# A change to a kernel

A Trainium2 kernel in raw Bass. Each change is traced through the code before it is run; then its result is given, and at the end why.

## The inputs

From the reference program:

~~~python
D_MODEL = 1024
BATCH = 1
SEQ = 512
DEPTH = 1
GRID_W = 64
CTX_LEN = 256
MIX_WIDTH = D_MODEL // 2
HEAD_DIM = 64
GQA_HEADS = MIX_WIDTH // HEAD_DIM
GQA_KV_HEADS = GQA_HEADS // 4
NA_HEADS = MIX_WIDTH // HEAD_DIM
NA_WIN_ROWS = 8
NA_WIN_COLS = 16
FOURIER_WIDTH = MIX_WIDTH
FOURIER_GROUPS = 4
FOURIER_GROUP_DIM = FOURIER_WIDTH // FOURIER_GROUPS
CONV_WIDTH = MIX_WIDTH
CONV_KERNEL = 31
N_BRANCHES = 4
N_EXPERTS = 16
N_EXPERT_GROUPS = 4
EXPERTS_PER_GROUP = N_EXPERTS // N_EXPERT_GROUPS
TOP_K = 2
EXPERT_FF = D_MODEL // 2
Q_BLOCK = 128
ROPE_THETA = 10000.0
EPS = 1e-6
ATTN_SCALE = HEAD_DIM ** -0.5
GQA_Q_WIDTH = GQA_HEADS * HEAD_DIM
GQA_KV_WIDTH = GQA_KV_HEADS * HEAD_DIM
NA_WIDTH = NA_HEADS * HEAD_DIM
PROJ_SIZES = (GQA_Q_WIDTH, GQA_KV_WIDTH, GQA_KV_WIDTH, NA_WIDTH, NA_WIDTH, NA_WIDTH,
              FOURIER_WIDTH, 2 * CONV_WIDTH, N_BRANCHES * D_MODEL)
PROJ_SPLITS = tuple(int(v) for v in np.cumsum(PROJ_SIZES)[:-1])
DEPTH_2 = 2
RET_HEADS = 4
def setup_inputs(seed=0):
    out = dict(first_inputs(seed))
    for name, value in second_inputs(seed + 1).items():
        if name != "x":
            out[name + "_2"] = value
    return out
def setup_inputs(seed=0):
    import zlib
    import numpy as np
    out = dict(_drawn_inputs(seed))
    spreads = {}
    factors = {'norm1_g': 3.274,
     'q_norm_g': 8.0,
     'k_norm_g': 8.0,
     'na_rpb': 8.0,
     'conv_b': 3.572,
     'conv_norm_g': 5.69,
     'attn_norm_w_2': 2.677,
     'ret_norm_w_2': 6.888,
     'dsa_kv_norm_w_2': 8.0,
     'final_norm_w_2': 2.669}
    for name, (base, spread) in spreads.items():
        noise = np.random.default_rng([zlib.crc32(name.encode()), seed]).standard_normal(out[name].shape)
        drawn = base * np.exp(spread * noise) if base else spread * noise
        out[name] = jnp.asarray(drawn.astype(out[name].dtype))
    for name, factor in factors.items():
        out[name] = (out[name] * factor).astype(out[name].dtype)
    return out
~~~

## The kernel

This version passes the check below. Parts that the changes do not touch are left out, as marked.

~~~python
from contextlib import ExitStack
import concourse.bass as bass
from concourse import mybir
import numpy as np
F32 = mybir.dt.float32
F32R = mybir.dt.float32r
I32 = mybir.dt.int32
ALU = mybir.AluOpType
ACT = mybir.ActivationFunctionType
AX = mybir.AxisListType
P = 128
D = 1024
S = 512
C = 256
HD = 64
NK = D // P
NT = S // P
NC = C // P
UN = 512
UK = UN // P
# ... lines 21 to 27 stand in the diff
FF = 4096
NHEADS = 16
KEYS = S + C
# ... lines 31 to 33 left out
WIN = 127
# ... lines 35 to 42 left out
V_BMOD, V_N1, V_N2, V_ATT, V_MLP, V_CB, V_CG, V_C, V_CC, V_ALL = 0, 48, 56, 64, 80, 96, 100, 104, 112, 120
# ... lines 44 to 47 left out
    def at(self, name, k=1):
# ... lines 49 to 53 left out
    def next(self, name, k=1):
        v = self.at(name, k)
        self.skip(name, k)
        return v
    def skip(self, name, k=1):
        self.n[name] = self.n.get(name, 0) + k
# ... lines 60 to 62 left out
        before = dict(self.n)
# ... lines 64 to 74 left out
        self.nc, self.ctx = nc, ctx
# ... lines 76 to 91 left out
def program(nc, t, out, turns, only_first=False):
    ctx = ExitStack()
    with ctx:
        def sb(name, shape, dt=F32):
            return ctx.enter_context(nc.sbuf_tensor(name, shape, dt))
        def flat(ap):
            return ap.rearrange("p a b -> p (a b)")
        sems = Sems(nc, ctx)
        X = sb("X", [P, NT, D])
        BIG = sb("BIG", [P, NT * D])
        hH, hL = sb("hH", [P, NK, S], F32R), sb("hL", [P, NK, S], F32R)
        aH, aL = sb("aH", [P, UK, S], F32R), sb("aL", [P, UK, S], F32R)
        W = [sb(f"W{i}", [P, UK, UN]) for i in range(2)]
        WH = [sb(f"WH{i}", [P, UK, UN], F32R) for i in range(2)]
        WL = [sb(f"WL{i}", [P, UK, UN], F32R) for i in range(2)]
        ST = [sb(f"ST{i}", [P, UK, S]) for i in range(2)]
        G = sb("G", [P, NK, S])
        Z = sb("Z", [P, 4, S + 2 * PADT])
        F = sb("F", [P, 2, 512])
        AT = sb("AT", [P, 3 * KEYS])
        QS = [sb(f"QS{i}", [P, S]) for i in range(2)]
        KS = [sb(f"KS{i}", [P, KEYS]) for i in range(2)]
        VS = [sb(f"VS{i}", [P, KEYS // P, HD]) for i in range(2)]
        ES = [sb(f"ES{i}", [P, 14, 64]) for i in range(2)]
        VT = sb("VT", [P, V_ALL])
        MODP = sb("MODP", [P, 52, 2])
        MOD = MODP[:, 4:52, :]
        CF = sb("CF", [P, 2, NK, 2])
# ... lines 120 to 122 left out
        IDN = sb("IDN", [P, P])
        MSK = sb("MSK", [P, 64])
        CM = sb("CM", [P, P])
        RNW = sb("RNW", [P, 256])
        RB = sb("RB", [P, NEXP])
        WR2 = sb("WR2", [P, NK, 2 * NEXP], F32R)
        WRH, WRL = WR2[:, :, 0:NEXP], WR2[:, :, NEXP:2 * NEXP]
        GATE = sb("GATE", [P, NT, NEXP])
        SM = sb("SM", [P, 4, 32])
        MXA, MXB, NM, DEN, RD = (sb(n, [P, 2]) for n in ("MXA", "MXB", "NM", "DEN", "RD"))
# ... lines 133 to 136 left out
        BKP = ctx.enter_context(nc.psum_tensor("BKP", [P, 2048], F32))
        BK = [BKP[:, i * 512:(i + 1) * 512] for i in range(4)]
        SC = ctx.enter_context(nc.psum_tensor("SCP", [P, 1024], F32))
        TP = ctx.enter_context(nc.psum_tensor("TPP", [P, 1024], F32))
        OB = [BK[0][:, 0:HD], BK[1][:, 0:HD]]
        OT = [BK[0][s * HD:(s + 1) * HD, :] for s in range(2)]
        SCS = [SC[:, :], BKP[:, 1024:2048]]
# ... lines 144 to 148 left out
        rpb_d = nc.dram_tensor("rpb_scratch", (8 * 15, 64, WIN), F32).ap()
        h2_d = nc.dram_tensor("h2_scratch", (S, D), F32).ap()
        yk_d = nc.dram_tensor("yk_scratch", (2 * S, D), F32).ap()
        XN = BIG[:].rearrange("p (t d) -> p t d", t=NT)
        BV = BIG[:].rearrange("p (k s) -> p k s", k=NK)
        cH = flat(aH[:]).rearrange("p (k s) -> p k s", k=NK)
        cL = flat(aL[:]).rearrange("p (k s) -> p k s", k=NK)
        CTX = [flat(ST[i][:])[:, 0:D] for i in range(2)]
        CTN = flat(G[:])[:, 0:2 * D].rearrange("p (t d) -> p t d", t=2)
# ... lines 158 to 164 left out
        SB = [AT[:, 2 * KEYS:3 * KEYS], flat(W[1][:, 2:4, :])[:, 0:KEYS]]
# ... lines 166 to 168 left out
        DENS, RDS = (F[:, 1, c * 8:c * 8 + 8].rearrange("p (s t) -> p s t", s=2) for c in range(2))
        TINY = F[:, 1, 16:17]
        RDW = [AT[:, c:c + 256].rearrange("p (t s c) -> p t s c", t=2, s=2) for c in (512, 1280)]
        WO2 = [BK[3], SC[:, 512:1024]]
        WOR = [ST[0][:], ST[1][:], G[:, 4:8, :], G[:, 0:4, :]]
        WOH = [[aH[:], aL[:], aH[:], WH[l][:]] for l in range(2)]
        WOL = [[WL[l][:], WL[1 - l][:], WL[l][:], aL[:]] for l in range(2)]
        TB = [TP[:, 0:512], TP[:, 512:1024], SC[:, 0:512], SC[:, 512:1024]]
        YF = F[:, 0, :]
# ... lines 178 to 184 stand in the diff
        CWR = F[0:NTAP, 1, :]
        WR = Z[:, 0, 0:NK * NEXP].rearrange("p (k e) -> p k e", k=NK)
        RPB = Z[0:120, 1, 0:WIN]
        RC = flat(ES[1][:])[:, 0:256].rearrange("p (t d) -> p t d", t=NT)
        RS = flat(ES[1][:])[:, 256:512].rearrange("p (t d) -> p t d", t=NT)
        GQ, GK = flat(ES[1][:])[:, 512:576], flat(ES[1][:])[:, 576:640]
        KNW = flat(ES[1][:])[:, 512:640]
        ONE = AT[:, 1024:1152]
        CVM, CVR, CVW = AT[:, 0:512], AT[:, 512:1024], AT[:, 1152:1664]
# ... lines 194 to 202 left out
        CU, CT = G[:, 0:4, :], G[:, 4:8, :]
# ... lines 204 to 211 left out
        IX = [SEL[:, tt, 0:(tt + 1) * P] for tt in range(NT)]
# ... lines 213 to 228 left out
        YT = [XN[:, 2 + b, :] for b in range(2)]
# ... lines 230 to 245 left out
        BANKS = [f"bank_free{j}" for j in range(4)]
        @block.sync
        def _(sp):
            T = Tally(sp, turns, "sp", {})
            slot = [0]
            def unit(src, n=UN, paused=False):
                s = slot[0]
                slot[0] ^= 1
                sp.wait_ge(sems["w_lo"], T.next("w_lo"))
                if paused:
                    sp.sem_inc(sems["paused"], 1)
                sp.dma_start(W[s][:, :, 0:n], src.rearrange("(k p) n -> p k n", p=P)).then_inc(sems[f"w_landed{s}"], 16)
            def blk(w, col, n=UN, paused=False):
                for r in range(2):
                    unit(w[r * UN:(r + 1) * UN, bass.ds(col, n)], n, paused)
            def load(dst, src, name):
                sp.dma_start(dst, src).then_inc(sems[name], 16)
            def row(ap, n):
                return ap.rearrange("(o n) -> o n", o=1).to_broadcast([P, n])
# ... lines 265 to 275 left out
            load(VR[V_CC:V_ALL, :], rows(t["c_ctx"]), "vec_landed")
# ... lines 277 to 329 stand in the diff
            def next_gates(u, col):
                sp.wait_ge(sems["side_lo"], T.next("side_lo", 4))
                sp.sem_inc(sems["paused"], 1)
                gate_unit(u, col)
# ... lines 334 to 408 left out
            def mixed_heads(wo):
# ... lines 410 to 447 left out
                sp.wait_ge(sems["head_o"], T.next("head_o", 2))
# ... lines 449 to 454 stand in the diff
            def na_bias(h, s):
                for rr in range(2):
                    src = bass.AP(rpb_d.tensor, h * (15 * 64 * WIN) + ((1 - rr) * 64 * WIN + 63),
# ... lines 458 to 557 left out
            pool.memset(RPB, 0.0).then_inc(sems["rpb_zero"], 1)
# ... lines 559 to 637 left out
        def _(pe):
# ... lines 639 to 662 left out
                    mm.then_inc(sems["gemm_done"], 4 // nj)
# ... lines 664 to 668 left out
            def blk(act, form, n=UN, nj=4, ready=None):
                unit(act, 0, form, n, True, False, nj, ready)
                unit(act, 4, form, n, False, True, nj, ready)
            def turn(name, src, nt, nk):
                for k in range(nk):
                    if k >= 2:
                        pe.wait_ge(sems[name + "_free"], T.next(name + "_free"))
                    for i in range(nt):
                        c0 = (k % 2) * 512 + i * P
                        mm = pe.transpose(TP[:, c0:c0 + P], src(i, k), IDN[:])
                    mm.then_inc(sems[name + "_tr"], 1)
                pe.wait_ge(sems[name + "_free"], T.next(name + "_free", min(2, nk)))
            def normed_blk():
# ... lines 682 to 684 left out
                    mm.then_inc(sems["norm_tr"], 1)
                def rest(j):
                    if j == 0:
                        for k in range(4, NK):
                            turned(k)
                pe.wait_ge(sems["norm_xn"], T.next("norm_xn", NT))
# ... lines 691 to 694 left out
            cols_of = lambda v: (lambda i, k: v[:, i, k * P:(k + 1) * P])
# ... lines 696 to 702 left out
            def mod_column(i):
                pe.wait_ge(sems["bank_free0"], T.next("bank_free0"))
                pe.wait_ge(sems["mod_out"], i)
                for j in range(4):
# ... lines 707 to 714 stand in the diff
                    pe.wait_ge(sems["bank_free0"], T.at("bank_free0"))
                for k in range(UK):
                    for wp in (WH, WL):
# ... lines 718 to 723 left out
            mod_column(NMOD - 1)
            T.skip("bank_free0", -1)
# ... lines 726 to 735 stand in the diff
            blk(h, "T", ready="norm_lo")
# ... lines 737 to 741 left out
            pe.wait_ge(sems["tm_ready"], T.next("tm_ready"))
# ... lines 743 to 748 stand in the diff
                for part in range(2):
                    for k in range(4):
                        mm = pe.matmul(SC[:, part * 512:(part + 1) * 512], TM[:, k, g * P:(g + 1) * P],
# ... lines 752 to 756 left out
                for part in range(2):
                    mm = pe.matmul(TP[:, 0:512], DG[:, part * P:(part + 1) * P], F[:, part, :],
                                   start=part == 0, stop=part == 1)
# ... lines 760 to 766 stand in the diff
                if n % 4 == 0:
# ... lines 768 to 776 left out
            def attend(count, loads, keys, PTB, read, beside=None):
                chunks = lambda n: range(0, keys(n % NT), 512)
                def scores(n):
# ... lines 780 to 783 left out
                    for c0 in range(0, nk, 512):
                        c1 = min(nk, c0 + 512)
                        dst = SCS[n % 2][:, c0:c1]
                        pe.matmul(dst, QX[s][:, tt * P:(tt + 1) * P], KX[s][:, c0:c1], start=True, stop=False,
                                  skip_group_check=True)
                        mm = pe.matmul(dst, QX[s][:, tt * P:(tt + 1) * P], KL[s][:, c0:c1], start=False, stop=True,
                                       skip_group_check=True)
# ... lines 791 to 877 left out
                    mm.then_inc(sems["norm_tr"], 1)
# ... lines 879 to 896 left out
                        pe.wait_ge(sems["norm_lo"], T.next("norm_lo", 2))
# ... lines 898 to 968 left out
            pe.wait_ge(sems["norm_xn"], T.next("norm_xn", NT))
            pe.wait_ge(sems["bc_gb"], T.next("bc_gb"))
            pe.wait_ge(sems["wr_lo"], T.next("wr_lo"))
            def routed(k):
                pe.wait_ge(sems["norm_lo"], T.next("norm_lo"))
# ... lines 974 to 980 left out
                    pe.wait_ge(sems["norm_free"], T.next("norm_free"))
# ... lines 982 to 984 left out
                mm.then_inc(sems["norm_tr"], 1)
                if k >= 2:
                    routed(k - 2)
            pe.wait_ge(sems["norm_free"], T.next("norm_free", 2))
# ... lines 989 to 1038 left out
                    mm.then_inc(sems["gemm_done"], 4)
# ... lines 1040 to 1074 left out
                    def go(j):
                        index()
                        if j == 3 and IXTURNS[u] == 5:
                            index()
# ... lines 1079 to 1156 left out
        def _(act):
# ... lines 1158 to 1160 left out
            def hi(raw=None):
                s = slot[0]
                slot[0] ^= 1
                act.wait_ge(sems[f"w_landed{s}"], T.next(f"w_landed{s}", 16))
                act.wait_ge(sems["gemm_done"], T.next("gemm_done:w", 4))
                act.activation(WH[s][:], W[s][:] if raw is None else raw, ACT.Copy).then_inc(sems["w_hi"], 1)
            def unit(evac=None, more=True):
                if more:
                    hi()
                T.skip("gemm_done:out", 4)
                if evac is not None:
                    T.skip("gemm_done:out", -4)
                    evac()
                    T.skip("gemm_done:out", 4)
            def blk(evac=None, more=True):
                unit()
                unit(evac, more)
                for b in BANKS:
                    T.skip(b)
            def out(j, nj=4):
                act.wait_ge(sems["gemm_done"], T.at("gemm_done:out", (j + 1) * (4 // nj)))
            def copies(dst, cols=UN, nj=4, ready=None, each=None):
                def go():
                    for j in range(nj):
                        out(j, nj)
                        if each:
                            each(j)
                        act.activation(dst(j), BK[j][:, 0:cols], ACT.Copy).then_inc(sems[BANKS[j]], 1)
                    for j in range(nj, 4):
                        act.sem_inc(sems[BANKS[j]], 1)
                    if ready:
                        act.wait_ge(sems[BANKS[nj - 1]], T.at(BANKS[nj - 1]))
                        act.sem_inc(sems[ready], 1)
                return go
# ... lines 1195 to 1201 left out
            def sink(name, nk, dst, w=S):
                for k in range(nk):
                    act.wait_ge(sems[name + "_tr"], T.next(name + "_tr"))
                    act.activation(dst(k), TP[:, (k % 2) * 512:(k % 2) * 512 + w], ACT.Copy).then_inc(
                        sems[name + "_free"], 1)
                act.wait_ge(sems[name + "_free"], T.next(name + "_free", nk))
            def split(name, nk, dst, w=S):
                T.skip(name + "_tr", nk)
# ... lines 1210 to 1215 stand in the diff
                    act.activation(dst[:, k, :], TB[k % 4], ACT.Copy, scale=scale(k)).then_inc(sems["norm_hi"], 1)
            def half_square(i, hf, ready):
                act.wait_ge(sems[ready], T.next(ready))
                cols = slice(hf * UN, (hf + 1) * UN)
                act.activation(XN[:, i, cols], X[:, i, cols], ACT.Square, scale=1.0 / 32,
                               accum_out=SM[:, hf, i:i + 1]).then_inc(sems["norm_ss"], 1)
            def tile_square(i, ready):
                act.wait_ge(sems[ready], T.next(ready))
                for hf in range(2):
                    cols = slice(hf * UN, (hf + 1) * UN)
                    act.activation(XN[:, i, cols], X[:, i, cols], ACT.Square, scale=1.0 / 32,
                                   accum_out=SM[:, hf, i:i + 1]).then_inc(sems["norm_ss"], 1)
            def squares(name, src, nt, ready=None):
                for i in range(nt):
                    if ready:
                        act.wait_ge(sems[ready], T.next(ready))
                    act.activation((CTN if nt == NC else XN)[:, i, :], src(i), ACT.Square, accum_out=SM[:, 0, i:i + 1]).then_inc(
                        sems[name + "_ss"], 1)
                    act.wait_ge(sems[name + "_ss"], T.next(name + "_ss"))
# ... lines 1235 to 1262 stand in the diff
                norms_in(i)
                for m in (2 * i + 2, 2 * i + 3):
                    if m < 2 * NMOD:
# ... lines 1266 to 1269 left out
                T.skip("bank_free0")
# ... lines 1271 to 1281 stand in the diff
                act.activation(vt[:, 0:nt, :], TM[:, 0:nt, P:256], ACT.Copy).then_inc(sems["act_self"], 1)
# ... lines 1283 to 1292 left out
            act.sem_inc(sems["st_filled1"], 1)
# ... lines 1294 to 1373 left out
            def mixed_attention(l):
# ... lines 1375 to 1387 left out
                        act.wait_ge(sems["norm_tr"], T.next("norm_tr"))
                        act.activation(hH[:, n - 2, :], WO2[n - 2], ACT.Copy).then_inc(sems["norm_hi"], 1)
# ... lines 1390 to 1395 left out
                        act.wait_ge(sems[["side_landed0", "side_landed1", "side_back0", "side_back1"][u]], T.next(["side_landed0", "side_landed1", "side_back0", "side_back1"][u], 16))
# ... lines 1397 to 1419 left out
                    body(i, i == 0, i == 5)
# ... lines 1421 to 1426 stand in the diff
            attend(8, lambda tt: KEYS, True, PTB_1, gates, True)
            hi(G[:, 4:8, :])
            def skip_banks():
                for b in BANKS:
                    T.skip(b)
# ... lines 1432 to 1441 left out
                act.activation(GWS[hb], GWS[hb], ACT.Sigmoid).then_inc(sems["act_ready"], 1)
# ... lines 1443 to 1464 left out
                act.activation(hH[:, k, :], BV[:, k, :], ACT.Copy).then_inc(sems["norm_hi"], 1)
# ... lines 1466 to 1492 left out
                        act.wait_ge(sems["gemm_done"], free + 4)
                    if m > 2:
                        act.wait_ge(sems["gemm_done"], done + 4 * (m - 2))
# ... lines 1496 to 1502 left out
                    act.wait_ge(sems["gemm_done"], done + 4 * (UNIT_AT[n + 1, 5] + 1))
# ... lines 1504 to 1523 left out
                        act.wait_ge(sems["gemm_done"], done + 4 * (UNIT_AT[n, 3] + 1))
# ... lines 1525 to 1531 left out
                act.activation(XN[:, i, :], XN[:, i, :], ACT.Copy, scale=GW[:, i, 0:1]).then_inc(sems["act_ready"], 1)
# ... lines 1533 to 1537 left out
                    sems["norm_ss"], 1)
                if i + 2 < NT:
                    weighted(i + 2)
                act.wait_ge(sems["norm_ss"], T.next("norm_ss"))
                act.wait_ge(sems["x4"], T.next("x4"))
                act.activation(Y2[:, i, :], XN[:, i, :], ACT.Square, scale=1.0 / 32, accum_out=SM[:, 1, i:i + 1]).then_inc(
                    sems["norm_ss"], 1)
                T.skip("norm_ss")
            act.wait_ge(sems["norm_rd"], T.next("norm_rd"))
            for i in (2, 3):
                act.activation(X[:, i, :], XN[:, i, :], ACT.Copy, scale=SM[:, 2, i:i + 1]).then_inc(sems["act_ready"], 1)
# ... lines 1549 to 1560 left out
                    def go(j):
                        relu()
                        if j == 3 and IXTURNS[u] == 5:
                            relu()
# ... lines 1565 to 1581 left out
                    act.sem_inc(sems["st_filled1"], 1)
# ... lines 1583 to 1590 left out
                    def go():
                        for j in range(4):
                            indexed(u)(j)
# ... lines 1594 to 1673 left out
        def _(v):
# ... lines 1675 to 1678 left out
            link_sem = "dve_self"
            def link(ins):
                ins.then_inc(sems[link_sem], 1)
                v.wait_ge(sems[link_sem], T.next(link_sem))
            def lo(raw=None):
                s = slot[0]
                slot[0] ^= 1
                v.wait_ge(sems["w_hi"], T.next("w_hi"))
                v.tensor_tensor(WL[s][:], W[s][:] if raw is None else raw, WH[s][:].bitcast(F32), ALU.subtract).then_inc(
                    sems["w_lo"], 1)
                T.skip("w_lo")
            def unit(evac=None, more=True):
                if more:
                    lo()
                if evac is not None:
                    evac()
                T.skip("gemm_done:out", 4)
            def blk(evac=None, more=True):
                unit()
                unit(evac, more)
                skip_banks()
            def skip_banks():
                for b in BANKS:
                    T.skip(b)
            def out(j):
                v.wait_ge(sems["gemm_done"], T.at("gemm_done:out", j + 1))
# ... lines 1705 to 1715 left out
            def normed(name, src, dst, nt):
                stats(src, name, nt, D)
# ... lines 1718 to 1729 stand in the diff
                    src = TP[:, (k % 2) * 512:(k % 2) * 512 + w]
                    if scale is None:
                        ins = v.tensor_copy(F[:, k % 2, 0:w], src)
                    elif bias is None:
                        ins = v.tensor_scalar(F[:, k % 2, 0:w], src, scale(k), None, ALU.mult)
                    else:
                        ins = v.tensor_scalar(F[:, k % 2, 0:w], src, scale(k), bias(k), ALU.mult, ALU.add)
# ... lines 1737 to 1744 stand in the diff
                link(v.tensor_scalar(m, SM[:, 0, i:i + 1], SM[:, 1, i:i + 1], EPS, ALU.add, ALU.add))
                v.tensor_scalar(half, m, -0.5, None, ALU.mult)
# ... lines 1747 to 1751 left out
            def tile_norm(i, count):
                y = root(i, "norm", count)
                v.tensor_scalar(XN[:, i, :], X[:, i, :], y, None, ALU.mult).then_inc(sems["norm_xn"], 1)
                T.skip("norm_xn")
            def split_direct(nk, H, L, scale):
                for k in range(nk):
                    v.wait_ge(sems["norm_hi"], T.next("norm_hi"))
                    v.scalar_tensor_tensor(L[:, k, :], TB[k % 4], scale(k), H[:, k, :].bitcast(F32), ALU.mult,
                                           ALU.subtract).then_inc(sems["norm_lo"], 1)
                T.skip("norm_tr", nk)
                v.wait_ge(sems["norm_lo"], T.next("norm_lo", nk))
# ... lines 1763 to 1782 left out
            v.sem_inc(sems["gemm_done"], 8)
# ... lines 1784 to 1788 left out
            for m in range(2):
                ins = v.tensor_copy(CF[:, 1, :, m], TP[:, V_C + 8 * m:V_C + 8 * m + 8])
# ... lines 1791 to 1793 left out
            link(v.tensor_tensor(CF[:, 0, :, :], CF[:, 0, :, :], CF[:, 1, :, :], ALU.mult))
            v.sem_inc(sems["cs_val"], 1)
# ... lines 1796 to 1820 stand in the diff
                norms_in(i)
                for m in (2 * i + 2, 2 * i + 3):
                    if m < 2 * NMOD:
                        mod_lo(m)
                v.wait_ge(sems["mod_col"], T.next("mod_col"))
# ... lines 1826 to 1846 stand in the diff
            unit()
            skip_banks()
# ... lines 1849 to 1851 left out
            v.wait_ge(sems["tm_in"], T.next("tm_in"))
# ... lines 1853 to 1860 stand in the diff
                    v.tensor_tensor(Z[:, j, PADT:PADT + S], BK[j], CT[:, j, :], ALU.mult).then_inc(sems[BANKS[j]], 1)
                v.wait_ge(sems[BANKS[3]], T.at(BANKS[3]))
            v.wait_ge(sems["rpb_stored"], T.at("rpb_stored", 16 * 8))
            link(v.memset(Z[:], 0.0))
            blk(conv_in, False)
            def attend(count, keys, bias, put_out, load_incs, other=None, beside=None):
                def remainders(s):
# ... lines 1868 to 1871 left out
                    v.tensor_tensor(KL[s][:, 0:nk], KS[s][:, 0:nk], KX[s][:, 0:nk].bitcast(F32),
                                    ALU.subtract).then_inc(sems["head_lo"], 1)
                def top(n, bias):
# ... lines 1875 to 1879 left out
                    if bias is None:
                        ins = v.tensor_reduce(NM[:, c:c + 1], SCS[c][:, 0:nk], AX.X, ALU.max, negate=True)
                    else:
                        v.sem_inc(sems["paused"], 1)
                        ins = bias(n // NT, n % NT, SCS[c], SB[c], NM[:, c:c + 1])
# ... lines 1885 to 1929 left out
                def go(i, s):
                    v.tensor_copy(ST[b][s * HD:(s + 1) * HD, bass.ds(i, 1), :].rearrange("p a q -> p (a q)"),
                                  OT[s]).then_inc(sems["head_oe"], 1)
# ... lines 1933 to 1940 left out
                def go(i, n):
                    if n < 4 or j0 == 0 or not (isinstance(i, int) and i == 3):
                        gate_lo(1 - n // 4, n % 4)
                    if isinstance(i, int) and i * 2 * NT + n == NTAP:
                        return
                    at = n if isinstance(i, int) and i == 0 else i * (2 * NT) + n
                    for j in (j0, j0 + 1):
                        x, w = Z[:, j, bass.ds(at, S)], CW[:, j, bass.ds(at, 1)]
                        if isinstance(i, int) and i == 0 and n == 0:
                            ins = v.tensor_scalar(CU[:, j, :], x, w, None, ALU.mult)
                        else:
                            ins = v.scalar_tensor_tensor(CU[:, j, :], x, w, CU[:, j, :], ALU.mult, ALU.add)
                    link(ins)
# ... lines 1954 to 1997 left out
                        v.wait_ge(sems["norm_hi"], T.next("norm_hi"))
                        v.tensor_tensor(hL[:, n - 2, :], WO2[n - 2], hH[:, n - 2, :].bitcast(F32), ALU.subtract).then_inc(
                            sems["norm_lo"], 1)
# ... lines 2001 to 2094 left out
                def go():
                    v.wait_ge(sems["act_ready"], 2 * i + hb + 1)
                    for j in range(4):
                        dst = BV[:, hb * 4 + j, :] if i == 0 else F[:, j % 2, :]
                        out(j)
                        v.tensor_tensor(dst, BK[j], GTS[hb][:, j, :], ALU.mult).then_inc(sems[BANKS[j]], 1)
                        if i:
                            v.wait_ge(sems[BANKS[j]], T.at(BANKS[j]))
                            link(v.tensor_tensor(BV[:, hb * 4 + j, :], BV[:, hb * 4 + j, :], F[:, j % 2, :], ALU.add))
                    v.wait_ge(sems[BANKS[3]], T.at(BANKS[3]))
                    v.sem_inc(sems["side_used"], 1)
# ... lines 2106 to 2130 left out
                v.wait_ge(sems["norm_hi"], T.next("norm_hi"))
                v.tensor_tensor(hL[:, k, :], BV[:, k, :], hH[:, k, :].bitcast(F32), ALU.subtract).then_inc(sems["norm_lo"], 1)
# ... lines 2133 to 2138 left out
            v.wait_ge(sems["x_landed"], 16 * 2 * NT)
# ... lines 2140 to 2159 left out
                def go():
                    for j in range(4):
                        xs = X[:, j, hb * UN:(hb + 1) * UN]
                        out(j)
                        v.tensor_tensor(F[:, j % 2, :], BK[j], GB[:, hb * UN:(hb + 1) * UN], ALU.mult).then_inc(
                            sems[BANKS[j]], 1)
                        v.wait_ge(sems[BANKS[j]], T.at(BANKS[j]))
                        link(v.tensor_tensor(xs, xs, F[:, j % 2, :], ALU.add))
                        v.sem_inc(sems["x2"], 1)
                        if hb and j:
                            tile_norm(j - 1, 5 if j == 1 else 1)
                    if hb:
                        tile_norm(3, 1)
# ... lines 2173 to 2176 left out
            v.wait_ge(sems["norm_lo"], T.next("norm_lo", NK))
            v.wait_ge(sems["norm_xn"], T.at("norm_xn", 0))
# ... lines 2179 to 2286 left out
                def rest(j):
                    v.wait_ge(sems["hid_hi"], T.next("hid_hi"))
                    v.tensor_tensor(aL[:, j, :], F[:, j % 2, :], aH[:, j, :].bitcast(F32), ALU.subtract).then_inc(
                        sems["hid_lo"], 1)
                def go():
                    for j in range(4):
                        out(j)
                        if j >= 2:
                            v.wait_ge(sems["hid_lo"], T.next("hid_lo"))
                        make(F[:, j % 2, :], j).then_inc(sems[BANKS[j]], 1)
                        if j:
                            rest(j - 1)
                    rest(3)
                    v.wait_ge(sems["hid_lo"], T.next("hid_lo", 2))
# ... lines 2301 to 2337 left out
                v.wait_ge(sems["act_ready"], 2 * NT + i + 1)
# ... lines 2339 to 2355 left out
            v.wait_ge(sems["norm_ss"], T.next("norm_ss", 2 * NT))
# ... lines 2357 to 2359 left out
            v.sem_inc(sems["norm_rd"], 1)
# ... lines 2361 to 2369 left out
                    v.wait_ge(sems["act_ready"], 3 * NT + i - 1)
                v.tensor_scalar(XN[:, i, :], XN[:, i, :], SM[:, 2, 4 + i:5 + i], None, ALU.mult).then_inc(sems["norm_xn"], 1)
            v.wait_ge(sems["norm_xn"], T.next("norm_xn", NT))
# ... lines 2373 to 2538 left out
    col = np.arange(64)
# ... lines 2540 to 2560 left out
        "k_ropec": tiles(np.repeat(np.cos(ang), 2, -1)),
        "k_ropes": tiles(np.repeat(np.sin(ang), 2, -1) * sign),
# ... lines 2563 to 2585 left out
    for _ in range(2):
# ... lines 2587 to 2593 left out
~~~

## The check

Each version is built for the chip and then run in the instruction-level simulator with its race detector on. The run must end, and the outputs must be finite and agree with the reference within bounds. A version can fail by a data race, a semaphore race, a deadlock, NaN or inf, wrong values, a read of memory that it has not written, or a refusal by the build. The simulator fills memory that was never written with NaN and refuses most reads of bytes that still belong to an earlier tile. The race detector takes semaphore waits and drains, with what follows from them, as order. Queue order serves between TensorE's matmuls and transposes, except in the row-tile case below; on another engine it does not order a compute instruction's write after an earlier compute instruction's read, whatever the distance. It also counts as data races, when nothing orders them, two engines on one PSUM bank and 32-partition quadrant, reads included; two matmuls from different row tiles of one tiling mode into one bank and quadrant; and two Pool instructions in which different Q7 cores both read or both write the same 16 partitions, the cores being counted from each operand's start partition. A wait on an engine's compute instruction covers its earlier compute instructions. Most reads of SBUF or PSUM bytes last written under another tensor's name are refused, padding included.

## Change 1, to the kernel above

~~~diff
--- before.py
+++ after.py
@@ -21,7 +21,8 @@
 SCALE = HD ** -0.5
 EPS = 1e-6
 NEG = -1.0e30
-NMOD = 12
+NMOD = 4
+NLATE = 8
 NTAP = 31
 PADT = NTAP // 2
 NEXP = 16
@@ -178,7 +179,14 @@
         QX = [flat(WH[s][:])[:, 0:S] for s in range(2)]
         KX = [flat(WH[s][:])[:, S:S + KEYS] for s in range(2)]
         KL = [flat(WH[s][:])[:, S + KEYS:S + 2 * KEYS] for s in range(2)]
-        MW = [W[0][:], W[1][:], G[:, 4:8, :], AT[:, 0:UK * UN].rearrange("p (k n) -> p k n", k=UK)]
+        MW = [W[0][:], W[1][:], G[:, 4:8, :], AT[:, 0:UK * UN].rearrange("p (k n) -> p k n", k=UK),
+              BV[:, 0:4, :], BV[:, 4:8, :]]
+        SQUARED = [flat(ST[0][:])[:, D:2 * D], flat(ST[1][:])[:, D:2 * D], SC[:, :], BKP[:, D:2 * D]]
+        MW_AT = [0, 1, 2, 3, 4, 5, 2, 3]
+        MW_SEM = ["w_landed0", "w_landed1", "w_landed2", "w_landed3", "side_landed0", "side_landed1"]
+        LATE = [X[:, 2 * u:2 * u + 2, :].rearrange("p t (h c) -> p (t h) c", h=2) for u in range(2)]
+        LSUM = [QS[0][:], QS[1][:], KS[0][:, 0:512], KS[1][:, 0:512]] + [G[:, i, :] for i in range(4)]
+        ONES = MODP[:, 0:2, :].rearrange("p a b -> p (a b)")
         GB, GF = AT[:, 0:D], AT[:, D:2 * D]
         DG = AT[:, 2048:2304]
         VR = F[0:V_ALL, 0, 0:P]
@@ -277,53 +285,76 @@
             load(CWR, t["conv_w"][0], "vec_landed")
             load(IDN[:], t["k_ident"], "vec_landed")
             def mod_unit(m):
-                load(MW[m % 4], t["w_mod"][0][m % 2 * UN:(m % 2 + 1) * UN, m // 2 * UN:(m // 2 + 1) * UN]
-                     .rearrange("(k p) n -> p k n", p=P), f"w_landed{m % 4}")
-            for m in range(4):
+                load(MW[MW_AT[m]], t["w_mod"][0][m % 2 * UN:(m % 2 + 1) * UN, m // 2 * UN:(m // 2 + 1) * UN]
+                     .rearrange("(k p) n -> p k n", p=P), MW_SEM[MW_AT[m]])
+            def late_unit(u):
+                if u < 2:
+                    sp.wait_ge(sems["norm_xn"], NC + NT)
+                else:
+                    sp.wait_ge(sems["mod_lo"], 2 * NMOD + u - 1)
+                load(LATE[u % 2], t["w_mod"][0][u % 2 * UN:(u % 2 + 1) * UN, (NMOD + u // 2) * UN:(NMOD + u // 2 + 1) * UN]
+                     .rearrange("(k p) n -> p k n", p=P), f"side_landed{u % 2}")
+            def rpb_row(h):
+                load(rpb_d[h * 15:(h + 1) * 15], RPB[h * 15:(h + 1) * 15, :].unsqueeze(1).to_broadcast([15, 64, WIN]),
+                     "rpb_stored")
+            for m in range(2):
                 mod_unit(m)
-            def small(m):
-                if m < 6:
-                    load(CTX[m - 4], t["ctx"][0, (m - 4) * P:(m - 3) * P, :], "ctx_landed")
-                elif m < 10:
-                    load(X[:, m - 6, :], t["x"][0, (m - 6) * P:(m - 5) * P, :], "x_landed")
-                elif m == 10:
-                    load(WR, t["w_router"].rearrange("(k p) e -> p k e", p=P), "wr_landed")
-                elif m == 11:
-                    sp.wait_ge(sems["rpb_zero"], T.next("rpb_zero"))
-                    load(RPB[:, 48:79], t["na_rpb"][0].rearrange("h m c -> (h m) c"), "rpb_landed")
-                elif m == 12:
-                    load(RC, t["k_ropec"], "tab_landed")
-                elif m == 13:
-                    load(RS, t["k_ropes"], "tab_landed")
-                elif m == 14:
-                    load(GQ, row(t["q_norm_g"][0], HD), "tab_landed")
-                elif m == 15:
-                    load(GK, row(t["k_norm_g"][0], HD), "tab_landed")
-                elif m == 16:
-                    load(MSK[:], t["k_colmask"], "tab_landed")
-                elif m == 17:
-                    load(CM[:], t["k_causal"], "tab_landed")
-                elif m == 18:
-                    load(RB[:], row(t["router_bias"], NEXP), "tab_landed")
-            for m in range(4, 2 * NMOD):
+            for i in range(NC):
+                load(CTX[i], t["ctx"][0, i * P:(i + 1) * P, :], "ctx_landed")
+            for m in range(2, 4):
+                mod_unit(m)
+            for i in range(NT):
+                load(X[:, i, :], t["x"][0, i * P:(i + 1) * P, :], "x_landed")
+            for m in range(4, 6):
+                mod_unit(m)
+            w = t["w_in"][0]
+            for m in range(6, 8):
                 sp.wait_ge(sems["mod_lo"], m - 3)
                 mod_unit(m)
-                small(m)
-            sp.wait_ge(sems["mod_lo"], 2 * NMOD)
-            w = t["w_in"][0]
+            blk(w, 512, 256)
+            load(WR, t["w_router"].rearrange("(k p) e -> p k e", p=P), "wr_landed")
+            load(RC, t["k_ropec"], "tab_landed")
+            load(RS, t["k_ropes"], "tab_landed")
+            load(GQ, row(t["q_norm_g"][0], HD), "tab_landed")
+            load(GK, row(t["k_norm_g"][0], HD), "tab_landed")
+            load(MSK[:], t["k_colmask"], "tab_landed")
+            load(CM[:], t["k_causal"], "tab_landed")
+            load(RB[:], row(t["router_bias"], NEXP), "tab_landed")
+            sp.wait_ge(sems["rpb_zero"], T.next("rpb_zero"))
+            load(RPB[:, 48:79], t["na_rpb"][0].rearrange("h m c -> (h m) c"), "rpb_landed")
+            blk(w, 1280)
+            blk(w, 1792)
+            blk(w, 0)
             sp.wait_ge(sems["rpb_landed"], T.next("rpb_landed", 16))
-            for h, (col, n) in enumerate(((512, 256), (1280, UN), (1792, UN), (0, UN), (1280, UN), (512, 256), (768, UN),
-                                          (1792, UN))):
-                blk(w, col, n)
-                load(rpb_d[h * 15:(h + 1) * 15], RPB[h * 15:(h + 1) * 15, :].unsqueeze(1).to_broadcast([15, 64, WIN]),
-                     "rpb_stored")
+            late_unit(0)
+            late_unit(1)
+            blk(w, 1280)
+            rpb_row(0)
+            rpb_row(1)
+            blk(w, 512, 256)
+            blk(w, 768)
+            late_unit(2)
+            late_unit(3)
+            rpb_row(2)
+            rpb_row(3)
+            blk(w, 1792)
+            late_unit(4)
+            late_unit(5)
+            rpb_row(4)
+            rpb_row(5)
             blk(w, 2304)
-            sp.wait_ge(sems["norm_tr"], T.next("norm_tr", NK))
+            late_unit(6)
+            late_unit(7)
+            sp.wait_ge(sems["norm_tr"], T.next("norm_tr", 2 * NK))
             load(BV[:, 0:4, :], t["k_dftc"].rearrange("(k p) s -> p k s", p=P), "fou_landed")
             load(BV[:, 4:8, :], t["k_dfts"].rearrange("(k p) s -> p k s", p=P), "fou_landed")
             sp.wait_ge(sems["st_filled1"], 4)
             load(DG, t["k_dftg"], "fou_landed")
+            rpb_row(6)
+            rpb_row(7)
             blk(w, 3328)
+            for u in range(8, 2 * NLATE):
+                late_unit(u)
             blk(w, 2816)
             def gate_unit(u, col):
                 load(gblk(GWS[u]), t["w_in"][0][:, bass.ds(col, 256)].rearrange("(k p) c -> p k c", p=P), f"side_landed{u}")
@@ -449,6 +480,7 @@
                 sp.sem_inc(sems["paused"], 1)
             for s in range(2):
                 sp.wait_ge(sems[f"st_written{s}"], T.at(f"st_written{s}", stored(STORES_1, s, "nv" if s else "kv")))
+            sp.wait_ge(sems["mod_lo"], 2 * NMOD + 2 * NLATE)
             for u in range(2):
                 gate_unit(u, 3840 + 256 * u)
             sp.wait_ge(sems["rpb_stored"], T.at("rpb_stored", 16 * 8))
@@ -707,8 +739,6 @@
                     mm = pe.transpose(TP[:, j * 4:j * 4 + 4], F[0:4, 0, j * P:(j + 1) * P], IDN[0:4, 0:4])
                 mm.then_inc(sems["mod_col"], 1)
             pe.wait_ge(sems["bank_free0"], T.next("bank_free0"))
-            for b in range(4):
-                T.skip(f"w_landed{b}", 16 * 2 * NMOD // 4)
             for m in range(2 * NMOD):
                 pe.wait_ge(sems["mod_lo"], m + 1)
                 if m % 2 == 0 and m > 0:
@@ -726,10 +756,21 @@
             pe.wait_ge(sems["mod_out"], NMOD)
             pe.wait_ge(sems["norm_xn"], T.next("norm_xn", NC))
             turn("norm", cols_of(CTN), NC, NK)
+            blk(cx, "T", 256, 2, "norm_lo")
             pe.wait_ge(sems["norm_xn"], T.next("norm_xn", NT))
-            turn("norm", cols_of(XN), NT, NK)
-            blk(cx, "T", 256, 2, "norm_lo")
-            blk(cx, "F")
+            def x_turned(k0):
+                def go(j):
+                    k = k0 + j
+                    if k >= 2:
+                        pe.wait_ge(sems["norm_free"], T.next("norm_free"))
+                    for i in range(NT):
+                        c0 = (k % 2) * 512 + i * P
+                        mm = pe.transpose(TP[:, c0:c0 + P], XN[:, i, k * P:(k + 1) * P], IDN[:])
+                    mm.then_inc(sems["norm_tr"], 1)
+                return go
+            unit(cx, 0, "F", UN, True, False, each=x_turned(0))
+            unit(cx, 4, "F", UN, False, True, each=x_turned(4))
+            pe.wait_ge(sems["norm_free"], T.next("norm_free", 2))
             pe.wait_ge(sems["tm_ready"], T.next("tm_ready"))
             turn("sink", cols_of(TM), NC, 1)
             blk(cx, "T", UN, 2)
@@ -743,6 +784,15 @@
             turn("sink", cols_of(TM), NT, 1)
             blk(h, "T")
             blk(h, "T")
+            def late_sums(first):
+                for i in range(first, first + 4):
+                    pe.wait_ge(sems["mod_lo"], 2 * NMOD + 2 * (i + 1))
+                    for j in range(4):
+                        c = 512 + (i * 4 + j) * 4
+                        mm = pe.matmul(TP[:, c:c + 4], LSUM[i][:, j * P:(j + 1) * P], ONES, start=True, stop=True,
+                                       skip_group_check=True)
+                mm.then_inc(sems["mod_col"], 1)
+            late_sums(0)
             pe.wait_ge(sems["fou_landed"], T.next("fou_landed", 48))
             pe.wait_ge(sems["fou_in"], T.next("fou_in"))
             for g in range(4):
@@ -760,7 +810,9 @@
                 mm.then_inc(sems["fo_b"], 1)
             pe.wait_ge(sems["fo_o"], T.next("fo_o"))
             blk(h, "F")
+            late_sums(4)
             blk(h, "F")
+            pe.wait_ge(sems["mod_out"], NMOD + 2)
             def gates(n):
                 u, j, half = n // 4, n % 4 // 2, n % 2
                 wh, wl = gblk(GWH[u]), gblk(GWL[u])
@@ -1210,6 +1262,10 @@
                 for k in range(nk):
                     act.wait_ge(sems[name + "_free"], T.next(name + "_free"))
                     act.activation(dst[:, k, :], F[:, k % 2, 0:w], ACT.Copy).then_inc(sems[name + "_hi"], 1)
+            def x_split(ks):
+                for k in ks:
+                    act.wait_ge(sems["norm_free"], T.next("norm_free"))
+                    act.activation(hH[:, k, :], F[:, k % 2, :], ACT.Copy).then_inc(sems["norm_hi"], 1)
             def split_direct(nk, dst, scale):
                 for k in range(nk):
                     act.wait_ge(sems["norm_tr"], T.next("norm_tr"))
@@ -1235,28 +1291,27 @@
             act.wait_ge(sems["vec_cp"], T.next("vec_cp"))
             act.activation(CF[:, 0, :, :], CF[:, 1, :, :], ACT.Sigmoid).then_inc(sems["cs_sig"], 1)
             def norms_in(i):
-                if i in (3, 4):
-                    act.wait_ge(sems["ctx_landed"], T.next("ctx_landed", 16))
-                    act.activation(CTN[:, i - 3, :], CTX[i - 3], ACT.Square, accum_out=SM[:, 0, i - 3:i - 2]).then_inc(
-                        sems["norm_ss"], 1)
-                if i == 5:
+                if i == 0:
+                    act.wait_ge(sems["ctx_landed"], T.next("ctx_landed", 16 * NC))
+                    for j in range(NC):
+                        act.activation(CTN[:, j, :], CTX[j], ACT.Square, accum_out=SM[:, 0, j:j + 1]).then_inc(
+                            sems["norm_ss"], 1)
+                if i == 2:
                     act.wait_ge(sems["norm_rd"], T.next("norm_rd"))
-                if 5 <= i < 9:
-                    act.wait_ge(sems["x_landed"], T.next("x_landed", 16))
-                    act.activation(XN[:, i - 5, :], X[:, i - 5, :], ACT.Square, accum_out=SM[:, 0, i - 5:i - 4]).then_inc(
-                        sems["norm_ss"], 1)
-                if i == 9:
-                    act.wait_ge(sems["norm_rd"], T.next("norm_rd"))
-                    act.wait_ge(sems["wr_landed"], T.next("wr_landed", 16))
-                    act.activation(WRH, WR, ACT.Copy).then_inc(sems["wr_hi"], 1)
+                    act.wait_ge(sems["x_landed"], T.next("x_landed", 16 * NT))
+                    for j in range(NT):
+                        act.activation(SQUARED[j], X[:, j, :], ACT.Square,
+                                       accum_out=SM[:, 0, j:j + 1]).then_inc(sems["norm_ss"], 1)
                     T.skip("norm_ss", NC + NT)
+                    T.skip("norm_rd")
             act.wait_ge(sems["cs_val"], 1)
             act.activation(CR[:, :, 0:2], CF[:, 0, :, :], ACT.Copy).then_inc(sems["mod_hi"], 1)
             def mod_hi(m):
-                act.wait_ge(sems[f"w_landed{m % 4}"], T.next(f"w_landed{m % 4}", 16))
+                landed = MW_SEM[MW_AT[m]]
+                act.wait_ge(sems[landed], T.next(landed, 16))
                 if m >= 2:
                     act.wait_ge(sems["mod_used"], m - 1)
-                act.activation(WH[m % 2][:], MW[m % 4], ACT.Copy).then_inc(sems["mod_hi"], 1)
+                act.activation(WH[m % 2][:], MW[MW_AT[m]], ACT.Copy).then_inc(sems["mod_hi"], 1)
             mod_hi(0)
             mod_hi(1)
             for i in range(NMOD):
@@ -1271,11 +1326,19 @@
             hi()
             act.wait_ge(sems["mod_out"], NMOD)
             split("norm", NK, cH, C)
-            split("norm", NK, hH[:])
             s = begin(STORES_1, "ctx_kv")
             blk(copies(lambda j: TM[:, j, 0:256], 256, 2, "tm_in"))
             s1 = begin(STORES_1, "ctx_nk")
-            blk(copies(lambda j: ST[s1][:, j, 0:C], C, 4, "st_filled1"))
+            unit()
+            T.skip("norm_tr", NK)
+            x_split(range(0, 4))
+            hi()
+            x_split(range(4, NK))
+            act.wait_ge(sems["wr_landed"], T.next("wr_landed", 16))
+            act.activation(WRH, WR, ACT.Copy).then_inc(sems["wr_hi"], 1)
+            unit(copies(lambda j: ST[s1][:, j, 0:C], C, 4, "st_filled1"), False)
+            for b in BANKS:
+                T.skip(b)
             def kv_sink(nt, ready):
                 vt = flat(ST[0][:, 2:4, :]).rearrange("p (t c) -> p t c", t=8)
                 sink("sink", 1, lambda k: ST[0][:, 0, 0:nt * P], nt * P)
@@ -1421,6 +1484,8 @@
                 output(5)
                 T.skip("head_o:free", 2)
             act.sem_inc(sems["gt_ev"], 1)
+            for u in range(2):
+                T.skip(f"side_landed{u}", 16 * NLATE)
             for q in range(4):
                 gate_hi(0, q)
             attend(8, lambda tt: KEYS, False, PTB_1, gates)
@@ -1718,12 +1783,12 @@
                 for i in range(nt):
                     v.tensor_scalar(dst[:, i, :], src(i), SM[:, 2, i:i + 1], None, ALU.mult).then_inc(sems[name + "_xn"], 1)
                 v.wait_ge(sems[name + "_xn"], T.next(name + "_xn", nt))
-            def split(name, nk, H, L, scale, bias=None, w=S):
+            def split(name, nk, H, L, scale, bias=None, w=S, ks=None):
                 def rest(k):
                     v.wait_ge(sems[name + "_hi"], T.next(name + "_hi"))
                     v.tensor_tensor(L[:, k, :], F[:, k % 2, 0:w], H[:, k, :].bitcast(F32), ALU.subtract).then_inc(
                         sems[name + "_lo"], 1)
-                for k in range(nk):
+                for k in ks or range(nk):
                     v.wait_ge(sems[name + "_tr"], T.next(name + "_tr"))
                     if k >= 2:
                         v.wait_ge(sems[name + "_lo"], T.next(name + "_lo"))
@@ -1737,8 +1802,9 @@
                     ins.then_inc(sems[name + "_free"], 1)
                     if k:
                         rest(k - 1)
-                rest(nk - 1)
-                v.wait_ge(sems[name + "_lo"], T.next(name + "_lo", 2))
+                if k == nk - 1:
+                    rest(nk - 1)
+                    v.wait_ge(sems[name + "_lo"], T.next(name + "_lo", 2))
             def root(i, name, count):
                 v.wait_ge(sems[name + "_ss"], T.next(name + "_ss", count))
                 m, half, y, work = SM[:, 3, i:i + 1], SM[:, 3, 8 + i:9 + i], SM[:, 2, i:i + 1], SM[:, 3, 16 + i:17 + i]
@@ -1796,25 +1862,18 @@
             v.wait_ge(sems["mod_hi"], 1)
             link(v.tensor_tensor(CR[:, :, 2:4], CF[:, 0, :, :], CR[:, :, 0:2].bitcast(F32), ALU.subtract))
             T.skip("bank_free0", NMOD)
+            v.memset(ONES, 1.0)
             def norms_in(i):
-                if i == 5:
+                if i == 1:
                     stats(None, "norm", NC, D)
                     for j in range(NC):
                         v.tensor_scalar(CTN[:, j, :], CTX[j], SM[:, 2, j:j + 1], None, ALU.mult).then_inc(sems["norm_xn"], 1)
                     v.wait_ge(sems["norm_xn"], T.next("norm_xn", NC))
-                if i == 9:
+                if i == 3:
                     stats(None, "norm", NT, D)
-                if 9 <= i < 11:
-                    for j in (2 * i - 18, 2 * i - 17):
-                        v.tensor_scalar(XN[:, j, :], X[:, j, :], SM[:, 2, j:j + 1], None, ALU.mult).then_inc(
-                            sems["norm_xn"], 1)
-                if i == 11:
-                    v.wait_ge(sems["norm_xn"], T.next("norm_xn", NT))
-                    v.wait_ge(sems["wr_hi"], T.next("wr_hi"))
-                    v.tensor_tensor(WRL, WR, WRH.bitcast(F32), ALU.subtract).then_inc(sems["wr_lo"], 1)
             def mod_lo(m):
                 v.wait_ge(sems["mod_hi"], m + 2)
-                v.tensor_tensor(WL[m % 2][:], MW[m % 4], WH[m % 2][:].bitcast(F32), ALU.subtract).then_inc(sems["mod_lo"], 1)
+                v.tensor_tensor(WL[m % 2][:], MW[MW_AT[m]], WH[m % 2][:].bitcast(F32), ALU.subtract).then_inc(sems["mod_lo"], 1)
             mod_lo(0)
             mod_lo(1)
             for i in range(NMOD):
@@ -1826,21 +1885,56 @@
                 v.tensor_reduce(MOD[:, i * 4:i * 4 + 4, :], TP[:, 0:16].rearrange("p (j h m) -> p j m h", h=2, m=2), AX.X,
                                 ALU.add).then_inc(sems["mod_out"], 1)
             v.wait_ge(sems["mod_out"], NMOD)
+            link(v.tensor_tensor(MOD[:, 0:16, :], MOD[:, 0:16, :], VT[:, V_BMOD:V_BMOD + 16].unsqueeze(2).to_broadcast([P, 16, 2]),
+                                 ALU.add))
+            for r, m in ((0, 0), (1, 1)):
+                ins = v.scalar_tensor_tensor(AF[:, r, :], MOD[:, 8:16, m], 1.0, VT[:, V_N1:V_N2], ALU.add, ALU.mult)
+            link(ins)
             lo()
-            link(v.tensor_tensor(MOD, MOD, VT[:, V_BMOD:V_N1].unsqueeze(2).to_broadcast([P, 48, 2]), ALU.add))
-            for r, c0, m, g in ((0, 8, 0, V_N1), (1, 8, 1, V_N1), (2, 32, 0, V_N2)):
-                ins = v.scalar_tensor_tensor(AF[:, r, :], MOD[:, c0:c0 + 8, m], 1.0, VT[:, g:g + 8], ALU.add, ALU.mult)
-            link(ins)
             split("norm", NK, cH, cL, lambda k: AF[:, 1, k:k + 1], lambda k: MOD[:, k, 1:2], C)
-            split("norm", NK, hH[:], hL[:], lambda k: AF[:, 0, k:k + 1], lambda k: MOD[:, k, 0:1])
+            for j in range(NT):
+                v.tensor_scalar(XN[:, j, :], X[:, j, :], SM[:, 2, j:j + 1], None, ALU.mult).then_inc(sems["norm_xn"], 1)
+            v.wait_ge(sems["norm_xn"], T.next("norm_xn", NT))
+            unit()
+            lo()
+            skip_banks()
+            T.skip("gemm_done:out", 4)
+            lo()
+            x_split = lambda ks: split("norm", NK, hH[:], hL[:], lambda k: AF[:, 0, k:k + 1], lambda k: MOD[:, k, 0:1], ks=ks)
+            x_split(range(0, 4))
             v.wait_ge(sems["tab_landed"], T.next("tab_landed", 16 * 7))
-            blk()
             v.wait_ge(sems["tm_in"], T.next("tm_in"))
             rms(heads4(TM[:, 0:NC, 0:P]), NC, 2, GK)
             v.sem_inc(sems["tm_ready"], 1)
+            lo()
+            x_split(range(4, NK))
+            v.wait_ge(sems["wr_hi"], T.next("wr_hi"))
+            v.tensor_tensor(WRL, WR, WRH.bitcast(F32), ALU.subtract).then_inc(sems["wr_lo"], 1)
+            T.skip("gemm_done:out", 8)
+            skip_banks()
             blk()
-            blk()
-            blk()
+            def late(u):
+                v.wait_ge(sems[f"side_landed{u % 2}"], 16 * (u // 2 + 2))
+                acc = LSUM[u // 2]
+                for k in range(UK):
+                    c = CF[:, 0, u % 2 * UK + k, 0:1]
+                    if u % 2 == 0 and k == 0:
+                        link(v.tensor_scalar(acc, LATE[0][:, 0, :], c, None, ALU.mult))
+                    else:
+                        link(v.scalar_tensor_tensor(acc, LATE[u % 2][:, k, :], c, acc, ALU.mult, ALU.add))
+                v.sem_inc(sems["mod_lo"], 1)
+            def late_columns(first):
+                v.wait_ge(sems["mod_col"], T.next("mod_col"))
+                c = 16 + 4 * first
+                at = 512 + 16 * first
+                link(v.tensor_tensor(MOD[:, c:c + 16, 0], TP[:, at:at + 64].rearrange("p (c n) -> p c n", n=4)[:, :, 0],
+                                     VT[:, V_BMOD + c:V_BMOD + c + 16], ALU.add))
+                v.sem_inc(sems["mod_out"], 1)
+            unit()
+            unit()
+            skip_banks()
+            late(0)
+            late(1)
             v.wait_ge(sems["tm_in"], T.next("tm_in"))
             unit()
             rms(heads4(TM), NT, 8, GQ)
@@ -1853,8 +1947,18 @@
             rms(heads4(TM[:, :, 0:P]), NT, 2, GK)
             rope(heads4(TM[:, :, 0:P]), NT, 2)
             v.sem_inc(sems["tm_ready"], 1)
-            for _ in range(4):
-                blk()
+            for u in (2, 4, 6):
+                unit()
+                late(u)
+                unit()
+                skip_banks()
+                late(u + 1)
+            late_columns(0)
+            for u in range(8, 2 * NLATE):
+                late(u)
+            blk()
+            late_columns(4)
+            link(v.scalar_tensor_tensor(AF[:, 2, :], MOD[:, 32:40, 0], 1.0, VT[:, V_N2:V_N2 + 8], ALU.add, ALU.mult))
             def conv_in():
                 for j in range(4):
                     out(j)
~~~

### Trace

1. Hunks in order.
 - NMOD goes from 12 to 4; NLATE=8 is added.
 - New aliases: MW[4], MW[5] in BIG; SQUARED in ST, SC and BKP banks 2-3; LATE in X; LSUM in QS, KS and G[:,0:4]; ONES in MODP[:,0:2].
 - SP: load order, late_unit on side_landed0/1, rpb rows spread out, norm_tr wait 2*NK, mod_lo wait before gate_unit.
 - PE: w_landed skips removed, x transposes placed inside the "F" block, late_sums into TP[:,512:640], mod_out wait.
 - ACT: x_split, norms_in regrouped, side_landed skip of 128.
 - DVE: split with ks, late(), late_columns, lo() calls interleaved.

2. Are early mod loads overwritten while in use? MW_AT is 0,1,2,3,4,5,2,3. Unit 6 reuses G[:,4:8] after mod_lo>=3 (units 0-2 subtracted), and unit 7 reuses AT after mod_lo>=4. mod_lo(m) first waits mod_hi, so the ACT read is covered too. The removed `mod_lo, 2*NMOD` wait used to guard W[0] and W[1]; now they are last used by units 0 and 1, and mod_lo>=4 already covers them.

3. Do the squares collide? CTX holds columns 0:1024 of ST[i]; SQUARED[0] and [1] hold 1024:2048. SC and BKP banks 2-3 are ACT outputs in fp32, legal in PSUM. The visible mod waits name bank_free0 and the transposes use TP. DVE's stats at i=3 precede its mod_out increment, and PE waits mod_out 4 before the first projection, so later writes of banks 2-3 follow. ACT rewrites SM[:,0] for x only after norm_rd from the ctx stats. XN is written after all mod units, so MW[4] and MW[5] in BIG are finished.

4. Does the lo() tally survive? Eleven projection blocks need 22 units. New prologue on DVE: lo 1, unit 2, lo 3, lo 4, lo 5, blk 6-7, two units 8-9. The old one was lo plus four blks, also 9. The late loop gives three pairs and one blk: 8, equal to the old four blks. gemm_done:out: 4+4+8+8+8=32, equal to the old 32. skip_banks runs four times in both. ACT hi: 1, two in ctx_kv, unit 4, hi 5, and the last unit has more=False; also the old 5.

5. Can the interleaved x transposes deadlock? PE unit 3 does k=0..3; k=2 waits a norm_free that DVE gives after lo 4. lo 4 needs hi 4, which needs gemm_done for unit 2 only. DVE k=2 waits norm_lo from rest(0), fed by ACT x_split. Unit 4 at k=6 needs DVE's k=4, which follows lo 5; hi 5 needs unit 3 done, already so. tm_in comes from the ctx_kv copies, earlier on ACT. The table loads precede blk(1280) on SP. Six norm_free waits plus two give 8. No cycle.

6. Is F[:,1,:] of k=3 kept for the delayed rest(3)? `x_split(range(0, 4))` ends with rest(2) done; the second call does k=4 into F[:,0] and then rest(3). Between them stands `rms(heads4(TM[:, 0:NC, 0:P]), NC, 2, GK)`. The scratch of rms and the place of TM are in left-out lines, so an overlap with F or XN can neither be shown nor excluded.

7. Late loads. late_unit(0) waits norm_xn>=6, so all X reads by DVE are done and ACT's are covered through norm_ss. late_unit(2) waits mod_lo>=9, that is late(0); unit 15 waits 22, that is late(13). Each X half is free and one DMA is in flight per semaphore. side_landed0: 16 from mod unit 4, then 8 times 16, total 144. late(0) waits 32, late(14) waits 144. ACT takes 16 and skips 128, also 144. The later `x_landed, 16 * 2 * NT` wait was already there, so X is loaded a second time before residual use.

8. Late order against SP. Issue: late 0,1 before units 9,10; late 2,3 after unit 14; 4,5 after 16; 6,7 after 18; 8-15 after 20. DVE does late 2 after lo 14, late 3 after lo 15, late 4 after 16, 5 after 17, 6 after 18, 7 after 19. late_unit(4) needs mod_lo 11 (late 2), and late(3) needs only late_unit(3). Unit 19 waits lo 17 and st_filled1 4, which need earlier PE blocks only. late_sums(0) needs mod_lo 16 after PE unit 18; lo 19 does not depend on it. late(8) follows late_columns(0). Unit 20 on PE needs lo 20, after late(15), whose loads stand behind unit 20's issue. lo 21 comes before late_columns(4), and its hi needs unit 19 only. No cycle.

9. Late matmul. LSUM[i] columns of 128 as lhsT against ONES [128,4] give the partition sum: TP columns 512 to 639, one bank. `v.memset(ONES, 1.0)` precedes many DVE increments, so a mod_lo wait covers it. late_columns(0) reads 512:576 into MOD 16:32; first=4 reads 576:640 into MOD 32:48. Bias indices match. The second late_sums waits mod_lo 18, after late_columns(0) linked. PE then waits mod_out 6 before attention. The CTX part needs MOD 0:16 only in the visible uses.

10. Reuse of QS, KS and G. Gate loads wait mod_lo 24, behind late_columns(0), hence behind the PE reads of LSUM 0-3. CTN was turned long before late(8) writes G[:,0]. CT is G[:,4:8], apart from LSUM. CU is first written after late_columns(4). Each acc step is linked, which meets the Trainium skill's warning that VectorE's drain does not make same-engine read-after-write safe.

11. Remaining counts. rpb rows: eight, 128. tab loads: seven. BV loads now wait norm_tr 16, all x transposes. The PE w_landed skips vanish with no visible PE use of that tally.

12. Weighing: nothing printed fails. The riskiest new access is the X overwrite by LATE, closed by `sp.wait_ge(sems["norm_xn"], NC + NT)` and the later reload. The unseen scratch of rms and place of TM leave doubt. The forecast is a pass.

Verdict before the run: it passes the check (chance of passing: 69 in 100).

### Result

The version passed the check. It also gave the right result on a Trainium2 chip.

## Why change 1 passed

A near version failed with a data race:

~~~text
RaceCondition: Single-core race (core 0)
WRITE(SM) without proper synchronization with prior op READ(SM) which is Activation instruction #776, but this WRITE is only synchronized with Activation instructions through #775.
Prior Instruction I-13971 : ACT Activation wait:S[norm_rd]>=2 out=[dt.float32@X_set+2048:[[4096, 128], [1, 1024]]] in=[dt.float32@BIG_set+2048:[[4096, 128], [1, 1024]], 0, dt.float32@SM_set+66:[[128, 128], [1, 1]], 0] func=ActivationFunctionType.Copy  update:S[act_ready]++1
[cut]
~~~

From that version to this one:

~~~diff
--- before.py
+++ after.py
@@ -1304,4 +1304,5 @@
                                        accum_out=SM[:, 0, j:j + 1]).then_inc(sems["norm_ss"], 1)
                     T.skip("norm_ss", NC + NT)
+                    T.skip("norm_rd")
             act.wait_ge(sems["cs_val"], 1)
             act.activation(CR[:, :, 0:2], CF[:, 0, :, :], ACT.Copy).then_inc(sems["mod_hi"], 1)
~~~

The place that could most easily have broken is ACT's count of `norm_rd`. The removed `norms_in` waited on `norm_rd` twice, at `i == 5` and `i == 9`. The new one waits once, at `i == 2`, although DVE still calls `stats` twice, for the context and for x. The added `T.skip("norm_rd")` keeps ACT's tally at two.

Much later ACT executes `act.wait_ge(sems["norm_rd"], T.next("norm_rd"))` and then copies with `scale=SM[:, 2, i:i + 1]` for `i in (2, 3)`. With the skip the wait asks for 3, which by the old waits is the late `v.sem_inc(sems["norm_rd"], 1)` (the body of `stats` is left out).

The near version lacks only that skip. Its message shows `wait:S[norm_rd]>=2`, with output `X_set+2048` and scale `SM_set+66`: column 2 of row 2 of `SM`, the copy for i = 2. The x statistics already satisfy 2, so the read of `SM` had nothing ordering it against a write of `SM`. The writer is cut from the message; likely it is DVE's late norm.

The deciding rule, from the check, is that only waits, drains and what follows from them order two engines. Whether the near version would use a stale scale on a chip is not shown.

The trace in hindsight. The forecast was right. 

The deciding risk was not closed. Step 3 used the one remaining `norm_rd` wait, "only after norm_rd from the ctx stats", but did not count the wait that was removed. Step 11, on remaining counts, leaves `norm_rd` out, and step 1 does not list its skip. The pass therefore rests in part on a tally that was not traced.

Step 6 rested on left-out lines, the scratch of `rms` and the place of `TM`. Step 11's "no visible PE use" rested on left-out lines too. The pass settles both doubts for the simulator, and the right result on the chip agrees. Steps 4, 7, 8 and 9 recount correctly.

To carry over. When a change drops a wait on a counted semaphore but keeps its increments, recount that engine's tally up to its next wait on the name. A wait one too low can still pass, and can leave a far later read unordered.
